# A change to a kernel

A Trainium2 kernel in raw Bass. Each change is traced through the code before it is run; then its result is given, and at the end why.

## The inputs

From the reference program:

~~~python
D_MODEL = 1024
BATCH = 1
SEQ = 1024
DEPTH = 2
DEC_BATCH = 8
DEC_SEQ = 16
PAST_LEN = 1024
CHUNK = 64
N_MIXERS = 2
N_ATT_LAYERS = (DEPTH + 1) // 2
N_MLP_LAYERS = DEPTH // 2
N_HEADS = 8
QK_NOPE_DIM = 128
QK_ROPE_DIM = 64
V_HEAD_DIM = 128
Q_LORA_RANK = 384
KV_LORA_RANK = 256
ROPE_THETA = 10000.0
Q_BLOCK = 128
SGU_CHUNK = 128
SGU_WIDTH = D_MODEL
SGU_GROUPS = 8
SGU_GROUP_DIM = SGU_WIDTH // SGU_GROUPS
D_FF = 4 * D_MODEL
EPS = 1e-6
kernel_name = 'hybrid_mla_chunkmlp_streaming_step'
_drawn_inputs = setup_inputs
def setup_inputs(seed: int = 0) -> dict:
    key = jax.random.key(seed)
    ks = iter(jax.random.split(key, 48))
    def nrm(shape, scale):
        return jax.random.normal(next(ks), shape, jnp.float32) * scale
    def gain(shape):
        return 1.0 + nrm(shape, 0.05)
    NA, NB = N_ATT_LAYERS, N_MLP_LAYERS
    return {
        'x_prompt': nrm((BATCH, SEQ, D_MODEL), 1.0),
        'x_sample': nrm((DEC_BATCH, DEC_SEQ, D_MODEL), 1.0),
        'cache_ckv': nrm((NA, DEC_BATCH, PAST_LEN, KV_LORA_RANK), 1.0),
        'cache_kpe': nrm((NA, DEC_BATCH, PAST_LEN, QK_ROPE_DIM), 1.0),
        'c_prompt': nrm((BATCH, D_MODEL), 1.0),
        'c_sample': nrm((DEC_BATCH, D_MODEL), 1.0),
        'ada_w': nrm((DEPTH, D_MODEL, 6 * D_MODEL), 0.5 * D_MODEL ** -0.5),
        'ada_b': nrm((DEPTH, 6 * D_MODEL), 0.02),
        'norm1_g': gain((DEPTH, D_MODEL)),
        'norm2_g': gain((DEPTH, D_MODEL)),
        'ffn_w1': nrm((DEPTH, D_MODEL, D_FF), D_MODEL ** -0.5),
        'ffn_w2': nrm((DEPTH, D_FF, D_MODEL), D_FF ** -0.5),
        'mla_w_in': nrm((NA, D_MODEL, Q_LORA_RANK + KV_LORA_RANK + QK_ROPE_DIM), D_MODEL ** -0.5),
        'mla_g_qa': gain((NA, Q_LORA_RANK)),
        'mla_g_kva': gain((NA, KV_LORA_RANK)),
        'mla_w_q_up': nrm((NA, Q_LORA_RANK, N_HEADS * (QK_NOPE_DIM + QK_ROPE_DIM)), Q_LORA_RANK ** -0.5),
        'mla_w_uk': nrm((NA, KV_LORA_RANK, N_HEADS, QK_NOPE_DIM), KV_LORA_RANK ** -0.5),
        'mla_w_uv': nrm((NA, KV_LORA_RANK, N_HEADS, V_HEAD_DIM), KV_LORA_RANK ** -0.5),
        'mla_g_qn': gain((NA, QK_NOPE_DIM)),
        'mla_g_qr': gain((NA, QK_ROPE_DIM)),
        'mla_g_kn': gain((NA, QK_NOPE_DIM)),
        'mla_g_kr': gain((NA, QK_ROPE_DIM)),
        'mla_w_o': nrm((NA, N_HEADS * V_HEAD_DIM, D_MODEL), (N_HEADS * V_HEAD_DIM) ** -0.5),
        'cm_w_in': nrm((NB, D_MODEL, 2 * SGU_WIDTH), D_MODEL ** -0.5),
        'cm_g_v': gain((NB, SGU_WIDTH)),
        'cm_w_s': nrm((NB, SGU_GROUPS, SGU_CHUNK, SGU_CHUNK), SGU_CHUNK ** -0.5),
        'cm_b_s': gain((NB, SGU_GROUPS, SGU_CHUNK)),
        'cm_w_o': nrm((NB, SGU_WIDTH, D_MODEL), SGU_WIDTH ** -0.5),
    }
def setup_inputs(seed=0):
    import zlib
    import numpy as np
    out = dict(_drawn_inputs(seed))
    spreads = {}
    factors = {'cache_ckv': 3.66,
     'cache_kpe': 6.95,
     'mla_g_qa': 8.0,
     'mla_g_qn': 8.0,
     'mla_g_qr': 8.0,
     'mla_g_kn': 8.0,
     'cm_b_s': 5.901}
    for name, (base, spread) in spreads.items():
        noise = np.random.default_rng([zlib.crc32(name.encode()), seed]).standard_normal(out[name].shape)
        drawn = base * np.exp(spread * noise) if base else spread * noise
        out[name] = __import__('jax').numpy.asarray(drawn.astype(out[name].dtype))
    for name, factor in factors.items():
        out[name] = (out[name] * factor).astype(out[name].dtype)
    return out
~~~

## The kernel

This version passes the check below. Parts that the changes do not touch are left out, as marked.

~~~python
from contextlib import ExitStack
import numpy as np
import concourse.bass as bass
from concourse import mybir
F32 = mybir.dt.float32
F32R = mybir.dt.float32r
BF16 = mybir.dt.bfloat16
ALU = mybir.AluOpType
ACT = mybir.ActivationFunctionType
AX = mybir.AxisListType
P = 128
D = 1024
KT = D // P
SEQ = 1024
NB = 8
TS = 16
TT = SEQ // P + 1
NTOK = TT * P
SAMPLE = TT - 1
# ... lines 20 to 45 left out
    def sem(self, name):
        sem = self.nc.alloc_semaphore(f"{self.name}_{name}")
        Phase.semaphores.append(sem)
        return sem
    def sems(self, name, n):
        return [self.sem(f"{name}{i}") for i in range(n)]
class Steps:
    def __init__(self, eng, sem):
        self.eng, self.sem, self.n, self.base = eng, sem, 0, 0
    def then(self, ins):
        self.n += 1
        ins.then_inc(self.sem, 1)
    def done(self):
        self.eng.wait_ge(self.sem, self.base + self.n)
    def run(self, ins):
        self.then(ins)
        self.done()
# ... lines 63 to 66 left out
def f(ap):
    return ap.bitcast(F32)
# ... lines 69 to 98 left out
    rows = io["mod"][layer].rearrange("b (s j n) -> s j b n", j=4, n=n)
# ... lines 100 to 144 left out
        mod_tab_in, mod_w_used, mod_step = ph.sem("mod_tab_in"), ph.sem("mod_w_used"), ph.sem("mod_step")
# ... lines 146 to 158 left out
        stored = ph.sems("stored", 2)
# ... lines 160 to 452 left out
def prompt_attention_phase(nc, psum, io, ident, c_silu, cqT, ckvT, krT):
    PAIRS = H // 2
# ... lines 455 to 466 left out
    before = [sum(len(c) for c in chunks[:n]) for n in range(N + 1)]
    C = before[N]
    assert C % 2 == 0
    with Phase(nc, "patt") as ph:
# ... lines 471 to 507 left out
        s_ready = ph.sem("s_ready")
# ... lines 509 to 516 left out
        stored = ph.sems("stored", 2)
        gg_ready = ph.sem("gg_ready")
        mod_w_in, mod_tab_in = ph.sem("mod_w_in"), ph.sem("mod_tab_in")
        mod_w_used = ph.sem("mod_w_used")
# ... lines 521 to 525 left out
        with nc.Block() as block:
# ... lines 527 to 534 left out
                def load_mod_w(p, i):
                    sp.wait_ge(mod_w_used, p * 4 + (i + 1))
                    sp.dma_start(mod_w[:], io["ada_w_att"][p * 2 + i // 2, i % 2]).then_inc(mod_w_in, 16)
# ... lines 538 to 671 left out
            def _(dve):
                def tile(p, t, step):
# ... lines 674 to 676 left out
                    for j in range(2):
# ... lines 678 to 680 left out
                        last = dve.scalar_tensor_tensor(q_tok[:, s, j, :], q[:, 0:DN], rs[:, s, j:j + 1], gg[:],
# ... lines 682 to 879 left out
        q_ready, sq_ready, ss_ready, r_ready = ph.sem("q_ready"), ph.sem("sq_ready"), ph.sem("ss_ready"), ph.sem("r_ready")
# ... lines 881 to 883 left out
        lat_f_ready, wide_ready, s_raw, done = ph.sem("lat_f_ready"), ph.sem("wide_ready"), ph.sem("s_raw"), ph.sem("done")
# ... lines 885 to 1031 left out
def sample_attention_phase(nc, psum, io, ident, wuk, qe, qrT, s_new):
    T = PAST // P
    CW = 384
    LAST = D - 2 * CW
    KEYS = PAST + TS
    PT, SB = 7, 6
    with Phase(nc, "satt") as ph:
# ... lines 1039 to 1065 left out
        sq_ready = ph.sem("sq_ready")
# ... lines 1067 to 1070 left out
        s_ready = ph.sem("s_ready")
# ... lines 1072 to 1080 left out
        out_raw, out_ready, stored = ph.sem("out_raw"), ph.sem("out_ready"), ph.sem("stored")
# ... lines 1082 to 1092 left out
        with nc.Block() as block:
# ... lines 1094 to 1295 left out
            def _(pe):
# ... lines 1297 to 1328 left out
                def after(b, slot):
# ... lines 1330 to 1376 left out
SF = 2
SLABS = FT // SF
GT = 3
GN = NTOK // GT
# ... lines 1381 to 1387 stand in the diff
PAIRS = TT // 2
FIRST, SECOND = (0, 1, 2, 6), (3, 4, 5, 7)
A11, A12, A22, A21, S1, S2, S4 = range(7)
S3 = A21
B11, B21, B22, T1, T2, B12, T4 = range(7)
T3 = B12
P2, P3, P4, P7, P1, P6, P5 = range(7)
FACTORS = {P1: (A11, B11), P2: (A12, B21), P3: (S4, B22), P4: (A22, T4), P5: (S1, T1), P6: (S2, T2), P7: (S3, T3)}
JOBS = (P1, P6, P2, P3, P7, P4, P5)
READ, EVICTED = JOBS[0::2], JOBS[1::2]
N_READ, N_EVICT, N_JOBS = 4 * PAIRS + 2, 3 * PAIRS, 7 * PAIRS + 2
# ... lines 1399 to 1411 stand in the diff
    if t == SAMPLE:
        return PAIRS
    return (FIRST if t in FIRST else SECOND).index(t)
class Half:
    def __init__(self, nc, ph, layer):
        def sb(name, kb, shape, dt=F32):
            return place(nc, f"half{layer}_{name}", kb, shape, dt)
        self.layer = layer
# ... lines 1420 to 1434 left out
        self.acc = sb("acc", w, [P, PAIRS, 7, 512])
        self.acc8 = sb("acc8", w + 56, [P, D])
        def both(name, kb, shape):
            return sb(f"{name}_raw", kb, shape), sb(f"{name}_lo", kb, shape, F32R)
        s_raw, s_lo = both("s012", 206, [P, 3, 7, P])
# ... lines 1440 to 1442 left out
        self.s_raw = [s_raw[:, j] for j in range(3)] + [s3_raw[:], s8_raw[:]]
        self.s_lo = [s_lo[:, j] for j in range(3)] + [s3_lo[:], s8_lo[:]]
        self.s_hi = [sb(f"s_hi{j}", kb, [P, 7 if j < PAIRS else 3, P], F32R)
                     for j, kb in enumerate((136, 139.5, 174, 154, 144.5))]
        self.w1_raw, self.w1_lo = zip(*(both(f"w1_{i}", 146 + 4 * i, [P, KT, P]) for i in range(SF)))
        self.w1_hi = [sb(f"w1_hi{i}", 162 + 4 * i, [P, KT, P], F32R) for i in range(SF)]
        self.w2_raw, self.w2_lo = both("w2", 178, [P, 7, 512])
        self.w2_hi = sb("w2_hi", 192, [P, 7, 512], F32R)
        self.upd = [sb(f"upd{i}", kb, [P, 512]) for i, kb in enumerate((170, 172))]
        self.gates = [sb("gate_prompt", 184, [P, D]), sb("gate_sample", 198, [P, D])]
        self.makes_mod = layer == 0
# ... lines 1454 to 1456 left out
        def sem(name):
            return ph.sem(f"{name}{layer}")
        def sems(name, n):
            return ph.sems(f"{name}{layer}_", n)
# ... lines 1461 to 1464 left out
        self.gated, self.x_ready, self.x_stored = sem("gated"), sem("x_ready"), sems("x_stored", 2)
# ... lines 1466 to 1469 left out
        self.w1_in, self.w2_in, self.gates_in = sems("w1_in", SF), sem("w2_in"), sem("gates_in")
        self.w1_hi_ready, self.w1_ready = sem("w1_hi_ready"), sem("w1_ready")
        self.t_ready, self.w2_hi_ready, self.w2_ready = sem("t_ready"), sem("w2_hi_ready"), sem("w2_ready")
        self.hid_ready, self.relu_ready = sem("hid_ready"), sem("relu_ready")
# ... lines 1474 to 1481 stand in the diff
    def hidden_parts(self, u):
        i, n = u % 2, u // 2
        if n < 2:
            return [self.s012[:, :, ((A11, A21), (A12, A22))[i][n], :]]
        s3 = self.s_raw[3]
        return [s3[:, A11:A21 + 1:A21 - A11, :] if i == 0 else s3[:, A12:A22 + 1, :], self.s_raw[PAIRS][:, i, :]]
    def rows(self, t):
        if t == SAMPLE:
            return self.acc8[:]
        c = 0 if t in FIRST else 2
        return self.acc[:, pair_of(t), c:c + 2, :].rearrange("p a n -> p (a n)")
# ... lines 1493 to 1518 left out
        def sem(name):
            return ph.sem(f"gate_{name}")
# ... lines 1521 to 1539 left out
def w_slot(n):
# ... lines 1541 to 1550 left out
def mlp_stages(nc, psum, io, ident, c_silu):
    layer_io = ((io["x"], io["x_mid"]), (io["x_mid"], io["y"]))
    mixT = io["mixT"].rearrange("k p n -> p k n")
    mod_psum = psum[:, MOD_BANK, 0:FFN_N]
    LAST = SLABS - 1
    with Phase(nc, "mlp") as ph, nc.Block() as block:
        first, second, g = Half(nc, ph, 0), Half(nc, ph, 1), Gate(nc, ph)
        power_set = ph.sem("power_set")
        @block.sync
        def _(sp):
# ... lines 1561 to 1581 left out
            def load_w2(a, s):
                for i, slots in enumerate(((B11, B12), (B21, B22))):
                    for half in range(2):
                        sp.dma_start(a.w2_raw[:, slots[half], :],
                                     io["w2"][a.layer, s * SF + i, :, half * 512:half * 512 + 512]).then_inc(a.w2_in, 16)
            def load_mod_w(a, s, q):
                sp.dma_start(a.mod_w[:], io["ada_w_ffn"][s, q // 2, :, (q % 2) * MQ:(q % 2 + 1) * MQ, :]
# ... lines 1589 to 1601 stand in the diff
# ... lines 1602 to 1625 left out
            def next_w1(a, s):
                sp.wait_ge(a.hid_ready, s * U + U)
                for i in range(SF):
                    load_w1(a, s + 1, i)
# ... lines 1630 to 1638 left out
            def load_w(n):
                half, k = n // KT, n % KT
                if w_before(n) >= 0:
                    sp.wait_ge(g.w_ready, w_before(n) + 1)
                sp.dma_start(g.raw[w_slot(n)][:], io["cm_w_in"][k, :, (1 - half) * D:(2 - half) * D]
                             ).then_inc(g.raw_in[w_slot(n)], 16)
# ... lines 1645 to 1666 left out
# ... lines 1667 to 1694 stand in the diff
            load_w(6)
            load_w(7)
# ... lines 1697 to 1708 left out
            for b in range(NB):
                rows = slice(b * TS, (b + 1) * TS)
# ... lines 1711 to 1753 left out
# ... lines 1754 to 1761 stand in the diff
        def _(act):
# ... lines 1763 to 1785 left out
            def split_w1(a, s, i):
                act.wait_ge(a.w1_in[i], s * 16 + 16)
                act.activation(a.w1_hi[i][:], a.w1_raw[i][:], ACT.Copy).then_inc(a.w1_hi_ready, 1)
# ... lines 1789 to 1794 left out
            def relu(a, s, u):
                act.wait_ge(a.hid_ready, s * U + (u + 1))
                h = psum[:, H_BANK + u % H_BANKS, 0:GN].rearrange("p (g n) -> p g n", n=P)
                g0 = 0
                for x in a.hidden_parts(u):
                    g1 = g0 + (x.shape[1] if len(x.shape) == 3 else 1)
                    last = act.activation(x, h[:, g0:g1, :] if len(x.shape) == 3 else h[:, g0, :], ACT.Relu)
                    g0 = g1
                last.then_inc(a.relu_ready, 1)
            def split_s(a, s, j):
                act.wait_ge(a.sum_ready if j < 3 else a.sum3_ready, s + 1)
                act.activation(a.s_hi[j][:], a.s_raw[j], ACT.Copy).then_inc(a.s_hi_ready, 1)
            def evict(a, s, j, first):
                for m, product in enumerate(EVICTED):
                    n = 7 * j + JOBS.index(product)
                    act.wait_ge(a.f_ready, s * N_JOBS + (n + 1))
                    if first:
                        out = a.acc[:, j, product, :]
# ... lines 1813 to 1819 stand in the diff
            def out_evicts(a, s, first):
                evict(a, s, 0, first)
                if first:
                    act.wait_ge(a.x_stored[1], 16 * (TT // 2))
# ... lines 1824 to 1830 left out
            def hidden(a, s):
                relu(a, s, 0)
                relu(a, s, 1)
                split_w2(a, s)
                relu(a, s, 2)
                split_w2_sums(a, s)
                relu(a, s, 3)
                inner(a, s)
# ... lines 1839 to 1846 left out
            def plain_slab(a, s):
                relu(a, s, 0)
                relu(a, s, 1)
                split_w2(a, s)
# ... lines 1851 to 1859 stand in the diff
                    act.activation(a.s_hi[j][:, 0:n], a.s_raw[j][:, 0:n], ACT.Copy).then_inc(a.s_hi_ready, 1)
                if s < LAST:
                    for i in range(SF):
# ... lines 1863 to 1950 left out
            for n in range(5, KT):
# ... lines 1952 to 1958 stand in the diff
# ... lines 1959 to 2006 left out
        def _(pool):
# ... lines 2008 to 2021 left out
            def add(a, s, n):
                part = a.acc[:, n // 3, EVICTED[n % 3], :]
                pool.wait_ge(a.evicted, s * N_EVICT + (n + 1))
                pool.wait_ge(a.added, s * N_EVICT + (n + 1) - N_EVICT)
                pool.tensor_tensor(part, part, a.upd[n % UPDS][:], ALU.add).then_inc(a.added, 1)
            def sums_3(a, s):
# ... lines 2028 to 2062 stand in the diff
            pool.memset(g.power, -0.5).then_inc(power_set, 1)
# ... lines 2064 to 2069 left out
            with pool.Fori(1, FAST) as s:
                sums_3(first, s)
# ... lines 2072 to 2085 stand in the diff
            pool.memset(g.ws[64:, 0, :, 0:64], 0.0).then_inc(g.ws_ready, 1)
# ... lines 2087 to 2096 left out
            for t in range(TT):
                rms(second, step, t)
            sums_3(second, 0)
            with pool.Fori(1, FAST) as s:
                sums_3(second, s)
# ... lines 2102 to 2109 stand in the diff
                return t.rearrange("p (a n) -> p a n", a=2)
            def split_wo(a, k):
                dve.wait_ge(a.wo_hi_ready, k + 1)
                dve.tensor_tensor(a.w_lo[:, k, :], a.w_raw[k % len(a.w_raw)][:], f(a.w_hi[:, k, :]), ALU.subtract
# ... lines 2114 to 2132 left out
            def norm(a, t):
# ... lines 2134 to 2141 left out
                dve.tensor_tensor(h, h, a.shift_t[:], ALU.add).then_inc(a.h_ready, 1)
            def split_hT(a, t):
                for half in range(2):
                    dve.wait_ge(a.hT_hi_ready, 2 * t + half + 1)
# ... lines 2146 to 2155 stand in the diff
                    dve.wait_ge(a.t_ready, s + 1)
                dve.tensor_tensor(a.w2_lo[:, slots, :], a.w2_raw[:, slots, :], f(a.w2_hi[:, slots, :]), ALU.subtract
                                  ).then_inc(a.w2_ready, 1)
            def w2_sums(a, s, step):
# ... lines 2160 to 2164 left out
                dve.tensor_tensor(w[:, T4, :], w[:, B21, :], w[:, T2, :], ALU.subtract).then_inc(a.t_ready, 1)
            def square(a, s, u):
                dve.wait_ge(a.relu_ready, s * U + (2 + u + 1))
# ... lines 2168 to 2191 stand in the diff
                    else:
                        dve.wait_ge(a.read, s * N_READ + (4 * j + m + 1 - N_READ))
                        dve.tensor_tensor(acc, acc, bank, ALU.add).then_inc(a.read, 1)
# ... lines 2195 to 2229 stand in the diff
                dve.wait_ge(a.mod_w_used, s * 4 + 4)
                dve.wait_ge(a.mod_tab_in, s * 16 + 16)
                dve.wait_ge(a.mod_stored, s * 64 + 64)
                mod_finish(dve, step, a.mod[:], mod_psum, a.mod_tab[:, BIAS, :], a.mod_tab).then_inc(a.mod_ready, 1)
            def steps(a, s):
                step = Steps(dve, a.dve_step)
# ... lines 2236 to 2296 stand in the diff
                        update(a, slot - 1)
# ... lines 2298 to 2309 left out
                step = steps(a, 0)
                w2_sums(a, 0, step)
# ... lines 2312 to 2317 stand in the diff
                inner(a, 0, step)
                outputs(a, 0, True)
            def gate_norm(t):
# ... lines 2321 to 2328 left out
                scale, shift = (g.first_scale, g.first_shift) if t < 2 else (g.scale_t, g.shift_t)
# ... lines 2330 to 2352 left out
            def gated(t):
                dve.wait_ge(g.mix_raw, t + 1)
                dve.wait_ge(g.z_ready, z_done(t, 3))
                for i in range(G):
                    u = g.z[:, t % 2, i * P:(i + 1) * P]
                    last = dve.scalar_tensor_tensor(u, psum[:, 6 + i // 4, (i % 4) * P:(i % 4 + 1) * P],
# ... lines 2359 to 2365 left out
            with dve.Fori(1, FAST) as s:
# ... lines 2367 to 2376 stand in the diff
                    split_w(v // 2 - 1)
# ... lines 2378 to 2381 left out
                if v == 14:
# ... lines 2383 to 2388 stand in the diff
            gate_hT(1)
# ... lines 2390 to 2413 left out
            with dve.Fori(1, FAST) as s:
# ... lines 2415 to 2424 stand in the diff
# ... lines 2425 to 2431 left out
            def product(a, t):
# ... lines 2433 to 2437 left out
            def transposes(a, t):
# ... lines 2439 to 2441 left out
                for k in range(KT):
                    mm = pe.transpose(psum[:, k // 4, (k % 4) * P:(k % 4 + 1) * P],
# ... lines 2444 to 2453 stand in the diff
                             a.hT[0][:, k, n * GN:(n + 1) * GN], a.hT[1][:, k, n * GN:(n + 1) * GN],
                             k == 0, k == KT - 1)
                mm.then_inc(a.hid_ready, 1)
            def mod_part(a, s, q):
                pe.wait_ge(a.mod_w_in, s * 64 + 16 * (q + 1))
                if q == 0:
                    pe.wait_ge(a.mod_ready, s + 1)
                mod_products(pe, mod_psum, c_silu, a.mod_w, q * MQ, MQ, FFN_N, q == 0, q == 3
                             ).then_inc(a.mod_w_used, 1)
            def product_of(a, bank, j, s_slot, w_slot, first, last):
                return mm3(pe, psum[:, bank, :], a.s_hi[j][:, s_slot, :], a.s_lo[j][:, s_slot, :],
                           a.w2_hi[:, w_slot, :], a.w2_lo[:, w_slot, :], first, last)
            def free_bank(a, s, n):
                j, place = n // 7, n % 7
                if place % 2:
# ... lines 2469 to 2499 stand in the diff
                t, half = ORDER[s - FAST][v // 2], v % 2
                j = pair_of(t)
                if v == 0:
                    pe.wait_ge(a.w2_ready, s * 2 + 2)
# ... lines 2504 to 2525 stand in the diff
# ... lines 2526 to 2536 left out
                hidden(a, 0, 3)
                pe.wait_ge(a.hT_ready, 2 * TT)
# ... lines 2539 to 2545 stand in the diff
# ... lines 2546 to 2553 left out
            def gate_product(t, n):
                part = n // 2
# ... lines 2556 to 2588 left out
# ... lines 2589 to 2603 stand in the diff
# ... lines 2604 to 2636 left out
def build_program(nc, io):
    Phase.semaphores = []
    with ExitStack() as ctx:
        psum = ctx.enter_context(nc.psum_tensor("psum", [P, 8, 512], F32))
        ident = ctx.enter_context(nc.sbuf_tensor("ident", [P, P], F32))
# ... lines 2642 to 2675 left out
    def rows(w):
        return w.reshape(-1, P, w.shape[-1])
    ada_w = a("ada_w")
    def steps(w, n):
        return w.reshape(2, HK, P, -1, 4 * n).transpose(3, 0, 2, 1, 4)
# ... lines 2681 to 2722 left out
    half = DR // 2
# ... lines 2724 to 2754 left out
~~~

## The check

Each version is built for the chip and then run in the instruction-level simulator with its race detector on. The run must end, and the outputs must be finite and agree with the reference within bounds. A version can fail by a data race, a semaphore race, a deadlock, NaN or inf, wrong values, a read of memory that it has not written, or a refusal by the build. The simulator fills memory that was never written with NaN and refuses most reads of bytes that still belong to an earlier tile.

## Change 1, to the kernel above

~~~diff
--- before.py
+++ after.py
@@ -1381,7 +1381,7 @@
 U = SF * GT
 V = 2 * TT
 F_BANKS, UPDS = 4, 2
-RING = (2, 3, 4, 5, 0)
+BANKS = (2, 3, 4, 5, 0, 6, 7) * 3 + (2, 3, 4, 5, 0, 2, 3, 4, 5)
 H_BANK, F_BANK, MOD_BANK, H_BANKS = 6, 2, 1, 2
 N_TAB = 3
 CHUNKS = (2, 3, 0, 1)
@@ -1399,13 +1399,14 @@
 PLAIN = 2
 FAST = SLABS - PLAIN
 N_S = PAIRS + 1
-SUMS_T, SUMS_S, SUMS_S3 = 3, 3, 4
+SUMS_T, SUMS_S, SUMS_S3 = 3, 2, 4
 N_STEPS = SUMS_T + SUMS_S
 ADDED = FAST * N_EVICT
+JOINS = 6
 MQ = 2
 ORDER = ([t for pair in zip(FIRST, SECOND) for t in pair] + [SAMPLE], list(range(TT)))
-def bank_of(n):
-    return RING[n % len(RING)]
+def bank_before(n):
+    return max((m for m in range(n) if BANKS[m] == BANKS[n]), default=-1)
 def plain_bank(n):
     return F_BANK + n % F_BANKS
 def pair_of(t):
@@ -1474,8 +1475,8 @@
         self.sq_ready, self.sum_ready, self.sum3_ready = sem("sq_ready"), sem("sum_ready"), sem("sum3_ready")
         self.s_hi_ready, self.s_ready, self.f_ready = sem("s_hi_ready"), sem("s_ready"), sem("f_ready")
         self.read, self.evicted, self.dve_step = sem("read"), sem("evicted"), sem("dve_step")
-        self.joined, self.merged = sem("joined"), sem("merged")
-        self.upd_ready, self.added, self.stored = sem("upd_ready"), sem("added"), sems("stored", 3)
+        self.joined, self.scaled = sem("joined"), sem("scaled")
+        self.out_ready, self.added, self.stored = sem("out_ready"), sem("added"), sems("stored", 3)
         if self.makes_mod:
             self.mod_w_in, self.mod_tab_in, self.mod_w_used = sem("mod_w_in"), sem("mod_tab_in"), sem("mod_w_used")
             self.mod_ready, self.mod_stored, self.mod_step = sem("mod_ready"), sem("mod_stored"), sem("mod_step")
@@ -1589,13 +1590,13 @@
                              ).then_inc(a.mod_w_in, 16)
             def load_mod_tab(a, s):
                 sp.dma_start(a.mod_tab[:], mod_tables(io["ada_tab_ffn"][s], FFN_N)).then_inc(a.mod_tab_in, 16)
-            def later_mod_w(a, s):
-                for q in range(1, 4):
-                    sp.wait_ge(a.mod_w_used, s * 4 + q)
-                    load_mod_w(a, s, q)
-            def next_mod(a, s):
+            def later_mod_w(a, s, q):
+                sp.wait_ge(a.mod_w_used, s * 4 + q)
+                load_mod_w(a, s, q)
+            def next_mod_w(a, s):
                 sp.wait_ge(a.mod_w_used, s * 4 + 4)
                 load_mod_w(a, s + 1, 0)
+            def next_mod_tab(a, s):
                 store_mod(a, s)
                 load_mod_tab(a, s + 1)
             def store_mod(a, s):
@@ -1667,28 +1668,33 @@
             load_mod_w(a, 0, 0)
             load_mod_tab(a, 0)
             with sp.Fori(0, FAST) as s:
+                later_mod_w(a, s, 1)
+                later_mod_w(a, s, 2)
                 next_w1(a, s)
-                later_mod_w(a, s)
-                next_mod(a, s)
+                later_mod_w(a, s, 3)
+                next_mod_w(a, s)
                 next_w2(a, s)
+                next_mod_tab(a, s)
+            later_mod_w(a, FAST, 1)
+            later_mod_w(a, FAST, 2)
+            next_w1(a, FAST)
             load_gates(a)
-            next_w1(a, FAST)
-            later_mod_w(a, FAST)
-            next_mod(a, FAST)
+            later_mod_w(a, FAST, 3)
+            next_mod_w(a, FAST)
             plain_w2(a, FAST)
+            next_mod_tab(a, FAST)
+            later_mod_w(a, LAST, 1)
+            later_mod_w(a, LAST, 2)
             sp.wait_ge(a.hid_ready, U * SLABS)
             load_w(0)
             load_w(1)
             load_table(sp, g.first_scale, io["mod"], 1, SCALE1, 0, g.first_tab_in)
             load_table(sp, g.first_shift, io["mod"], 1, SHIFT1, 0, g.first_tab_in)
-            for n in (2, 3):
-                load_w(n)
-                sp.wait_ge(a.mod_w_used, LAST * 4 + n - 1)
-                load_mod_w(a, LAST, n - 1)
+            load_w(2)
+            load_w(3)
+            later_mod_w(a, LAST, 3)
             load_gate_x(0)
             load_gate_x(1)
-            sp.wait_ge(a.mod_w_used, LAST * 4 + 3)
-            load_mod_w(a, LAST, 3)
             load_w(4)
             load_w(5)
             store_mod(a, LAST)
@@ -1754,8 +1760,8 @@
             with sp.Fori(0, FAST) as s:
                 next_w1(a, s)
                 next_w2(a, s)
+            next_w1(a, FAST)
             load_gates(a)
-            next_w1(a, FAST)
             plain_w2(a, FAST)
             wait_stored(sp, a)
         @block.scalar
@@ -1813,7 +1819,7 @@
                     else:
                         act.wait_ge(a.added, s * N_EVICT + (3 * j + m + 1 - UPDS))
                         out = a.upd[(3 * j + m) % UPDS][:]
-                    act.activation(out, psum[:, bank_of(n), :], ACT.Copy).then_inc(a.evicted, 1)
+                    act.activation(out, psum[:, BANKS[n], :], ACT.Copy).then_inc(a.evicted, 1)
             def split_next_w1(a, s, i):
                 act.wait_ge(a.hid_ready, s * U + U)
                 split_w1(a, s + 1, i)
@@ -1851,9 +1857,9 @@
                 act.activation(a.w2_hi[:, B12, :], a.w2_raw[:, B12, :], ACT.Copy).then_inc(a.w2_hi_ready, 1)
                 relu(a, s, 2)
                 relu(a, s, 3)
-                relu(a, s, 4)
                 for j in range(N_S):
                     if j == 3:
+                        relu(a, s, 4)
                         relu(a, s, 5)
                     n = A21 + 1 if j < PAIRS else 2
                     act.wait_ge(a.sq_ready, s * U + (4 if j < 3 else U))
@@ -1952,7 +1958,7 @@
                 split_w(n)
             act.wait_ge(g.ss_ready, 2)
             gate_hT(0)
-            act.wait_ge(first.added, ADDED + V * PLAIN)
+            act.wait_ge(first.out_ready, V * PLAIN + 1)
             gate_hT(1)
             wait_stored(act, first)
             for n in range(8, 12):
@@ -2028,35 +2034,40 @@
                 x, x8 = a.s_raw[3], a.s_raw[PAIRS]
                 step = Steps(pool, a.pool_step)
                 step.base = TT + s * SUMS_S3
+                pool.wait_ge(a.sq_ready, s * U + U - 1)
+                step.then(pool.tensor_tensor(x[:, S3, :], x[:, A21, :], x[:, A11, :], ALU.subtract))
                 pool.wait_ge(a.sq_ready, s * U + U)
-                step.run(pool.tensor_tensor(x[:, S1, :], x[:, A21, :], x[:, A22, :], ALU.add))
-                step.then(pool.tensor_tensor(x[:, S3, :], x[:, A21, :], x[:, A11, :], ALU.subtract))
+                step.run(pool.tensor_tensor(x[:, S2, :], x[:, S3, :], x[:, A22, :], ALU.add))
                 step.then(pool.tensor_tensor(x8[:, 2, :], x8[:, 0, :], x8[:, 1, :], ALU.add))
-                step.run(pool.tensor_tensor(x[:, S2, :], x[:, S1, :], x[:, A11, :], ALU.subtract))
+                step.run(pool.tensor_tensor(x[:, S1, :], x[:, S2, :], x[:, A11, :], ALU.add))
                 pool.tensor_tensor(x[:, S4, :], x[:, A12, :], x[:, S2, :], ALU.subtract).then_inc(a.sum3_ready, 1)
             def join(a):
                 pool.wait_ge(a.added, ADDED)
                 pool.wait_ge(a.read, FAST * N_READ)
                 for j in range(PAIRS):
-                    for n, (out, x) in enumerate(((P2, P1), (P6, P1), (P4, P7), (P4, P6))):
-                        if n == 3:
-                            pool.wait_ge(a.joined, 4 * j + 3)
-                        pool.tensor_tensor(a.acc[:, j, out, :], a.acc[:, j, out, :], a.acc[:, j, x, :], ALU.add
-                                           ).then_inc(a.joined, 1)
-            def plain_add(a, n):
-                v = n % V
-                part = a.rows(ORDER[n // V][v // 2])[:, (v % 2) * 512:(v % 2) * 512 + 512]
-                pool.wait_ge(a.upd_ready, n + 1)
-                if n < V:
-                    pool.wait_ge(a.merged, v // 4 + 1)
+                    c = a.acc[:, j]
+                    pool.tensor_tensor(c[:, P6, :], c[:, P6, :], c[:, P1, :], ALU.add).then_inc(a.joined, 1)
+                    pool.tensor_tensor(c[:, P2, :], c[:, P2, :], c[:, P1, :], ALU.add).then_inc(a.joined, 1)
+                    pool.wait_ge(a.joined, JOINS * j + 1)
+                    pool.tensor_tensor(c[:, P5, :], c[:, P5, :], c[:, P6, :], ALU.add).then_inc(a.joined, 1)
+                    pool.tensor_tensor(c[:, P4, :], c[:, P4, :], c[:, P7, :], ALU.add).then_inc(a.joined, 1)
+                    pool.wait_ge(a.joined, JOINS * j + 4)
+                    rest = c[:, P3:P7 + 1:P7 - P3, :]
+                    pool.tensor_tensor(rest, rest, c[:, P5:P5 + 1, :].to_broadcast([P, 2, 512]), ALU.add
+                                       ).then_inc(a.joined, 1)
+                    pool.tensor_tensor(c[:, P4, :], c[:, P4, :], c[:, P6, :], ALU.add).then_inc(a.joined, 1)
+            def scale(a, t):
+                if t == 0:
+                    pool.wait_ge(a.gates_in, 16 * (1 + NB))
+                pool.wait_ge(a.out_ready, V + 2 * t + 2)
+                pool.tensor_tensor(a.rows(t), a.rows(t), a.gates[0][:], ALU.mult).then_inc(a.scaled, 1)
+            def store(a, t):
+                if t < SAMPLE:
+                    pool.wait_ge(a.scaled, t + 1)
                 else:
-                    pool.wait_ge(a.added, ADDED + V)
-                pool.tensor_tensor(part, part, a.upd[n % UPDS][:], ALU.add).then_inc(a.added, 1)
-                if n // V == PLAIN - 1 and v % 2 == 1:
-                    t = v // 2
-                    pool.wait_ge(a.added, ADDED + n + 1)
-                    pool.wait_ge(a.x_stored[t % 2], 16 * ((TT + 1 - t % 2) // 2))
-                    pool.dma_start(layer_io[a.layer][1][t], a.rows(t), accum_op=ALU.add).then_inc(a.stored[min(t, 2)], 16)
+                    pool.wait_ge(a.out_ready, PLAIN * V + 1)
+                pool.wait_ge(a.x_stored[t % 2], 16 * ((TT + 1 - t % 2) // 2))
+                pool.dma_start(layer_io[a.layer][1][t], a.rows(t), accum_op=ALU.add).then_inc(a.stored[min(t, 2)], 16)
             for a in (first, second):
                 pool.sem_inc(a.added, N_EVICT)
                 pool.memset(a.power, -0.5).then_inc(power_set, 1)
@@ -2072,14 +2083,14 @@
                 for n in range(N_EVICT):
                     add(first, s, n)
             join(first)
-            for v in range(V * (PLAIN - 1)):
-                plain_add(first, v)
-            for v in range(V):
-                plain_add(first, V * (PLAIN - 1) + v)
-                if v == 11:
+            for t in range(SAMPLE):
+                scale(first, t)
+                store(first, t)
+                if t == 5:
                     rms(g, gate_step, 0)
-                if v == 13:
+                if t == 6:
                     rms(g, gate_step, 1)
+            store(first, SAMPLE)
             pool.memset(g.ws[:, 1], 0.0).then_inc(g.ws_zero, 1)
             pool.wait_ge(g.ws_in, 16)
             pool.wait_ge(g.ws_zero, 1)
@@ -2102,8 +2113,10 @@
                 for n in range(N_EVICT):
                     add(second, s, n)
             join(second)
-            for v in range(V * PLAIN):
-                plain_add(second, v)
+            for t in range(SAMPLE):
+                scale(second, t)
+                store(second, t)
+            store(second, SAMPLE)
         @block.vector
         def _(dve):
             def halves(t):
@@ -2146,10 +2159,11 @@
                     part = (slice(None), slice(4 * half, 4 * half + 4), tokens(t))
                     dve.tensor_tensor(a.hT[1][part], psum[:, half, :].rearrange("p (k n) -> p k n", k=4),
                                       f(a.hT[0][part]), ALU.subtract).then_inc(a.hT_ready, 1)
+            def split_w1_part(a, s, i, k0, k1):
+                dve.wait_ge(a.w1_hi_ready, s * SF + (i + 1))
+                return dve.tensor_tensor(a.w1_lo[i][:, k0:k1], a.w1_raw[i][:, k0:k1], f(a.w1_hi[i][:, k0:k1]), ALU.subtract)
             def split_w1(a, s, i):
-                dve.wait_ge(a.w1_hi_ready, s * SF + (i + 1))
-                dve.tensor_tensor(a.w1_lo[i][:], a.w1_raw[i][:], f(a.w1_hi[i][:]), ALU.subtract
-                                  ).then_inc(a.w1_ready, 1)
+                split_w1_part(a, s, i, 0, KT).then_inc(a.w1_ready, 1)
             def split_w2(a, s, n, slots, sums=True):
                 dve.wait_ge(a.w2_hi_ready, s * 2 + (n + 1))
                 if sums:
@@ -2168,24 +2182,26 @@
                 for x in a.hidden_parts(u):
                     last = dve.tensor_tensor(x, x, x, ALU.mult)
                 last.then_inc(a.sq_ready, 1)
-            def sums_012(a, s, step):
+            def sums_012(a, s, step, part):
                 def x(slot):
                     return a.s012[:, :, slot, :]
-                dve.wait_ge(a.sq_ready, s * U + 4)
-                step.run(dve.tensor_tensor(x(S1), x(A21), x(A22), ALU.add))
-                step.then(dve.tensor_tensor(x(S3), x(A21), x(A11), ALU.subtract))
-                step.run(dve.tensor_tensor(x(S2), x(S1), x(A11), ALU.subtract))
-                dve.tensor_tensor(x(S4), x(A12), x(S2), ALU.subtract).then_inc(a.sum_ready, 1)
+                dve.wait_ge(a.sq_ready, s * U + (3 + part))
+                if part == 0:
+                    step.then(dve.tensor_tensor(x(S3), x(A21), x(A11), ALU.subtract))
+                else:
+                    step.run(dve.tensor_tensor(x(S2), x(S3), x(A22), ALU.add))
+                    dve.tensor_tensor(x(S1), x(S2), x(A11), ALU.add)
+                    dve.tensor_tensor(x(S4), x(A12), x(S2), ALU.subtract).then_inc(a.sum_ready, 1)
+            def split_s_part(a, s, j, n0, n1):
+                dve.wait_ge(a.s_hi_ready, s * N_S + (j + 1))
+                return dve.tensor_tensor(a.s_lo[j][:, n0:n1], a.s_raw[j][:, n0:n1], f(a.s_hi[j][:, n0:n1]), ALU.subtract)
             def split_s(a, s, j, n=7):
-                n = n if j < PAIRS else (3 if n == 7 else 2)
-                dve.wait_ge(a.s_hi_ready, s * N_S + (j + 1))
-                dve.tensor_tensor(a.s_lo[j][:, 0:n], a.s_raw[j][:, 0:n], f(a.s_hi[j][:, 0:n]), ALU.subtract
-                                  ).then_inc(a.s_ready, 1)
+                split_s_part(a, s, j, 0, n).then_inc(a.s_ready, 1)
             def read(a, s, j, first, places=range(4)):
                 for m in places:
                     product = READ[m]
                     n = 7 * j + JOBS.index(product)
-                    acc, bank = a.acc[:, j, product, :], psum[:, bank_of(n), :]
+                    acc, bank = a.acc[:, j, product, :], psum[:, BANKS[n], :]
                     dve.wait_ge(a.f_ready, s * N_JOBS + (n + 1))
                     if first:
                         dve.tensor_copy(acc, bank).then_inc(a.read, 1)
@@ -2195,35 +2211,29 @@
             def read_8(a, s, first):
                 for half in range(2):
                     n = 7 * PAIRS + half
-                    acc, bank = a.acc8[:, half * 512:half * 512 + 512], psum[:, bank_of(n), :]
+                    acc, bank = a.acc8[:, half * 512:half * 512 + 512], psum[:, BANKS[n], :]
                     dve.wait_ge(a.f_ready, s * N_JOBS + (n + 1))
                     if first:
                         dve.tensor_copy(acc, bank).then_inc(a.read, 1)
                     else:
                         dve.wait_ge(a.read, s * N_READ + (4 * PAIRS + half + 1 - N_READ))
                         dve.tensor_tensor(acc, acc, bank, ALU.add).then_inc(a.read, 1)
-            def merge(a, step, j):
-                if j == 0:
-                    dve.wait_ge(a.gates_in, 16 * (1 + NB))
-                    dve.wait_ge(a.read, FAST * N_READ)
-                acc = a.acc8[:] if j == PAIRS else a.acc[:, j, 0:4, :].rearrange("p (t a) n -> p t (a n)", t=2)
-                if j < PAIRS:
-                    dve.wait_ge(a.joined, 4 * j + 4)
-                    step.run(dve.tensor_tensor(a.acc[:, j, P5, :], a.acc[:, j, P5, :], a.acc[:, j, P6, :], ALU.add))
-                    rest = a.acc[:, j, P3:P7 + 1:P7 - P3, :]
-                    step.run(dve.tensor_tensor(rest, rest, a.acc[:, j, P5:P5 + 1, :].to_broadcast([P, 2, 512]), ALU.add))
-                    gate = a.gates[0][:].unsqueeze(1).to_broadcast([P, 2, D])
-                else:
-                    gate = a.gates[1][:]
-                dve.tensor_tensor(acc, acc, gate, ALU.mult).then_inc(a.merged, 1)
             def output(a, s, v):
                 n = (s - FAST) * V + v
                 t, half = ORDER[s - FAST][v // 2], v % 2
                 dve.wait_ge(a.f_ready, FAST * N_JOBS + n + 1)
-                dve.wait_ge(a.added, ADDED + max(n - UPDS + 1, 0))
-                dve.tensor_tensor(a.upd[n % UPDS][:], psum[:, plain_bank(n), :],
-                                  a.gates[int(t == SAMPLE)][:, half * 512:half * 512 + 512], ALU.mult
-                                  ).then_inc(a.upd_ready, 1)
+                if s == LAST:
+                    dve.wait_ge(a.out_ready, V)
+                elif t == SAMPLE:
+                    dve.wait_ge(a.read, FAST * N_READ)
+                else:
+                    dve.wait_ge(a.joined, JOINS * (pair_of(t) + 1))
+                part = a.rows(t)[:, half * 512:half * 512 + 512]
+                dve.tensor_tensor(part, part, psum[:, plain_bank(n), :], ALU.add).then_inc(a.out_ready, 1)
+            def scale_8(a):
+                dve.wait_ge(a.gates_in, 16 * (1 + NB))
+                dve.wait_ge(a.out_ready, PLAIN * V)
+                dve.tensor_tensor(a.acc8[:], a.acc8[:], a.gates[1][:], ALU.mult).then_inc(a.out_ready, 1)
             def finish_mod(a, s):
                 step = Steps(dve, a.mod_step)
                 step.base = s * 2
@@ -2236,61 +2246,64 @@
                 step.base = s * N_STEPS
                 return step
             def hidden(a, s, step):
+                split_w1(a, s, 1)
                 square(a, s, 0)
                 square(a, s, 1)
                 w2_sums(a, s, step)
                 split_w2(a, s, 0, slice(0, T1))
                 square(a, s, 2)
+                sums_012(a, s, step, 0)
                 split_w2(a, s, 1, slice(T1, 7))
                 square(a, s, 3)
                 inner(a, s, step)
             def inner(a, s, step):
-                sums_012(a, s, step)
+                sums_012(a, s, step, 1)
                 for j in range(3):
                     split_s(a, s, j)
                 square(a, s, 4)
                 square(a, s, 5)
             def outputs(a, s, first):
-                read(a, s, 0, first, range(3))
-                split_s(a, s, 3)
-                read(a, s, 0, first, range(3, 4))
+                read(a, s, 0, first)
                 read(a, s, 1, first, range(2))
-                split_s(a, s, PAIRS)
+                split_s_part(a, s, 3, 0, 4)
                 read(a, s, 1, first, range(2, 4))
-                read(a, s, 2, first, range(1))
-                split_w1(a, s + 1, 0)
-                read(a, s, 2, first, range(1, 4))
-                split_w1(a, s + 1, 1)
-                read(a, s, 3, first)
+                split_s_part(a, s, 3, 4, 7).then_inc(a.s_ready, 1)
+                read(a, s, 2, first, range(2))
+                split_s(a, s, PAIRS, 3)
+                read(a, s, 2, first, range(2, 4))
+                split_w1_part(a, s + 1, 0, 0, KT // 2)
+                read(a, s, 3, first, range(2))
+                split_w1_part(a, s + 1, 0, KT // 2, KT).then_inc(a.w1_ready, 1)
+                read(a, s, 3, first, range(2, 4))
                 read_8(a, s, first)
                 if a.makes_mod:
                     finish_mod(a, s)
-            def plain_hidden(a, s, between):
+            def plain_hidden(a, s):
+                split_w1(a, s, 1)
                 square(a, s, 0)
                 square(a, s, 1)
                 split_w2(a, s, 0, slice(0, T1), False)
                 split_w2(a, s, 1, slice(B12, B12 + 1), False)
                 square(a, s, 2)
-                between(0)
                 square(a, s, 3)
-                between(1)
                 for j in range(3):
                     split_s(a, s, j, 4)
                 square(a, s, 4)
                 square(a, s, 5)
-                for j in range(3, N_S):
-                    split_s(a, s, j, 4)
-            def merging_slab(a, s):
-                step = steps(a, FAST)
-                plain_hidden(a, s, lambda j: merge(a, step, j))
+            def last_splits(a, s, v):
+                if v == 1:
+                    split_s(a, s, 3, 4)
+                if v == 3:
+                    split_s(a, s, PAIRS, 2)
+            def joining_slab(a, s):
+                plain_hidden(a, s)
                 for v in range(V):
                     output(a, s, v)
-                    if v in (1, 5, 9):
-                        merge(a, step, 2 + v // 4)
-                    if v in (10, 12):
-                        split_w1(a, s + 1, (v - 10) // 2)
-                    if a.makes_mod and v == 14:
-                        finish_mod(a, s)
+                    last_splits(a, s, v)
+                    if v == 12:
+                        split_w1(a, s + 1, 0)
+                if a.makes_mod:
+                    finish_mod(a, s)
             def project_steps(a, start):
                 for slot in range(start, TT):
                     if slot >= 1:
@@ -2312,6 +2325,7 @@
                 split_w2(a, 0, 0, slice(0, T1))
                 square(a, 0, 1)
                 square(a, 0, 2)
+                sums_012(a, 0, step, 0)
                 split_hT(a, SAMPLE)
                 split_w2(a, 0, 1, slice(T1, 7))
                 square(a, 0, 3)
@@ -2367,10 +2381,11 @@
                 step = steps(first, s)
                 hidden(first, s, step)
                 outputs(first, s, False)
-            merging_slab(first, FAST)
-            plain_hidden(first, LAST, lambda n: None)
+            joining_slab(first, FAST)
+            plain_hidden(first, LAST)
             for v in range(V):
                 output(first, LAST, v)
+                last_splits(first, LAST, v)
                 if v in (1, 3):
                     split_w(v // 2)
                 if v in (6, 8):
@@ -2383,6 +2398,7 @@
                     finish_mod(first, LAST)
                 if v == 16:
                     gate_norm(1)
+            scale_8(first)
             gate_hT(0)
             split_w(6)
             split_w(7)
@@ -2415,10 +2431,12 @@
                 step = steps(a, s)
                 hidden(a, s, step)
                 outputs(a, s, False)
-            merging_slab(a, FAST)
-            plain_hidden(a, LAST, lambda n: None)
+            joining_slab(a, FAST)
+            plain_hidden(a, LAST)
             for v in range(V):
                 output(a, LAST, v)
+                last_splits(a, LAST, v)
+            scale_8(a)
         @block.tensor
         def _(pe):
             def product_half(a, t, half):
@@ -2444,10 +2462,14 @@
                                       a.h[:, t % 2, k * P:(k + 1) * P], ident[:])
                     if k % 4 == 3:
                         mm.then_inc(a.hT_raw, 1)
-            def hidden(a, s, u):
+            def hidden(a, s, u, after=False):
                 i, n = u % 2, u // 2
                 if n == 0:
                     pe.wait_ge(a.w1_ready, s * SF + (i + 1))
+                if after and u == 0:
+                    pe.wait_ge(a.evicted, s * N_EVICT - 3)
+                if after and u == 1:
+                    pe.wait_ge(a.read, s * N_READ - 6)
                 pe.wait_ge(a.relu_ready, s * U + (u + 1))
                 for k in range(KT):
                     mm = mm3(pe, psum[:, H_BANK + u % H_BANKS, 0:GN], a.w1_hi[i][:, k, :], a.w1_lo[i][:, k, :],
@@ -2469,31 +2491,30 @@
                     pe.wait_ge(a.evicted, s * N_EVICT + (3 * j + place // 2 + 1))
                 else:
                     pe.wait_ge(a.read, s * N_READ + (4 * j + place // 2 + 1))
-            def seven(a, s, j):
-                if a.makes_mod:
-                    mod_part(a, s, j)
+            def seven(a, s, j, parts):
+                if a.makes_mod and j in parts:
+                    mod_part(a, s, parts.index(j) + 4 - len(parts))
                 pe.wait_ge(a.s_ready, s * N_S + (j + 1))
                 for place, product in enumerate(JOBS):
                     n = 7 * j + place
-                    if n >= len(RING):
-                        free_bank(a, s, n - len(RING))
+                    if bank_before(n) >= 0:
+                        free_bank(a, s, bank_before(n))
+                    elif BANKS[n] == H_BANK:
+                        pe.wait_ge(a.relu_ready, s * U + (U + H_BANKS))
                     s_slot, w_slot = FACTORS[product]
-                    product_of(a, bank_of(n), j, s_slot, w_slot, True, True).then_inc(a.f_ready, 1)
+                    product_of(a, BANKS[n], j, s_slot, w_slot, True, True).then_inc(a.f_ready, 1)
             def eighth(a, s):
                 pe.wait_ge(a.s_ready, s * N_S + N_S)
                 for half, terms in enumerate((((0, B11), (1, B21)), ((2, B22), (0, T3)))):
                     n = 7 * PAIRS + half
-                    free_bank(a, s, n - len(RING))
+                    free_bank(a, s, bank_before(n))
                     for i, (s_slot, w_slot) in enumerate(terms):
-                        mm = product_of(a, bank_of(n), PAIRS, s_slot, w_slot, i == 0, i == 1)
+                        mm = product_of(a, BANKS[n], PAIRS, s_slot, w_slot, i == 0, i == 1)
                     mm.then_inc(a.f_ready, 1)
-            def outputs(a, s, first):
+            def outputs(a, s, parts):
                 pe.wait_ge(a.w2_ready, s * 2 + 2)
-                if not first:
-                    pe.wait_ge(a.evicted, s * N_EVICT)
-                    pe.wait_ge(a.read, s * N_READ)
                 for j in range(PAIRS):
-                    seven(a, s, j)
+                    seven(a, s, j, parts)
                 eighth(a, s)
             def output(a, s, v):
                 n = (s - FAST) * V + v
@@ -2504,22 +2525,27 @@
                 if n == 0:
                     pe.wait_ge(a.evicted, FAST * N_EVICT)
                     pe.wait_ge(a.read, FAST * N_READ)
-                if a.makes_mod and v in (2, 5, 8, 11):
-                    mod_part(a, s, (v - 2) // 3)
+                if a.makes_mod and v in (4, 12):
+                    mod_part(a, s, 2 + v // 12)
                 pe.wait_ge(a.s_ready, s * N_S + (3 if j < 3 else N_S))
                 if n >= F_BANKS:
-                    pe.wait_ge(a.upd_ready, n - F_BANKS + 1)
+                    pe.wait_ge(a.out_ready, n - F_BANKS + 1)
                 s_slots = (0, 1) if t == SAMPLE or t in FIRST else (A21, A22)
                 for i, w_slot in enumerate(((B11, B21), (B12, B22))[half]):
                     mm = product_of(a, plain_bank(n), j, s_slots[i], w_slot, i == 0, i == 1)
                 mm.then_inc(a.f_ready, 1)
+            def all_hidden(a, s, after):
+                for u in range(U):
+                    if a.makes_mod and u in (2, 4):
+                        mod_part(a, s, u // 2 - 1)
+                    hidden(a, s, u, after)
             def slab(a, s):
-                for u in range(U):
-                    hidden(a, s, u)
-                outputs(a, s, False)
+                all_hidden(a, s, True)
+                pe.wait_ge(a.evicted, s * N_EVICT)
+                pe.wait_ge(a.read, s * N_READ)
+                outputs(a, s, (1, 3))
             def plain_slab(a, s):
-                for u in range(U):
-                    hidden(a, s, u)
+                all_hidden(a, s, s == FAST)
                 for v in range(V):
                     output(a, s, v)
             def project_steps(a, start):
@@ -2539,7 +2565,7 @@
                 hidden(a, 0, 4)
                 hidden(a, 0, 5)
                 pe.wait_ge(a.gated, TT)
-                outputs(a, 0, True)
+                outputs(a, 0, (0, 1, 2, 3))
             def gate_T(t):
                 pe.wait_ge(g.h_ready, t + 1)
                 if t >= 1:
@@ -2589,15 +2615,14 @@
             with pe.Fori(1, FAST) as s:
                 slab(first, s)
             plain_slab(first, FAST)
-            for u in range(U):
-                hidden(first, LAST, u)
+            all_hidden(first, LAST, False)
             for v in range(V):
                 output(first, LAST, v)
                 if v == 16:
                     pe.wait_ge(first.mod_ready, SLABS + 1)
                     gate_T(0)
             gate_T(1)
-            pe.wait_ge(first.upd_ready, V * PLAIN)
+            pe.wait_ge(first.out_ready, V * PLAIN)
             pe.wait_ge(first.mod_ready, SLABS + 1)
             gate_product(0, 0)
             gate_product(1, 0)
~~~

### Trace

1. Hunks in diff order.
- `RING` becomes `BANKS`, 21 + 9 = 30 entries. `bank_before` is new, `SUMS_S` is 2, `JOINS` is 6.
- Semaphores: `merged` and `upd_ready` go; `scaled` and `out_ready` come.
- SP: mod weight, w1, w2, gate and table loads are reordered.
- ACT: `evict` uses `BANKS`; `relu(a, s, 4)` moves; the wait before `gate_hT(1)` changes.
- Pool: `sums_3` has a new formula and new waits; `join` has six adds; `plain_add` is replaced by `scale` and `store`.
- DVE: w1 and s splits are cut in parts, `sums_012` is in two parts, `merge` is gone, `output` adds into acc, `scale_8` is new.
- PE: hidden bank waits, `bank_before` waits, new `mod_part` places, `out_ready` waits.

2. Constants. TT = 9, PAIRS = 4, V = 18, U = 6, N_READ = 18, N_EVICT = 12, N_JOBS = 30. `BANKS` has 30 entries, so every job has one. Jobs 21 to 29 use 2,3,4,5,0,2,3,4,5.

3. Do banks 6 and 7 collide with the hidden products? The last job in bank 6 is n = 19 (j = 2, place 5), the evicted count 3*2+2+1 = 9, and the next slab's u = 0 waits `s * N_EVICT - 3`, which is (s-1)*12+9. The last job in bank 7 is n = 20 (place 6), read count 4*2+3+1 = 12, and u = 1 waits `s * N_READ - 6`, which is (s-1)*18+12. Both match. In the other direction, jobs 5 and 6 have no earlier job; job 5 waits `relu_ready` at s*U+8, and job 6 follows it on PE. Since `square` waits 2+u+1, the count starts at 2, so 8 means all six relus. Jobs 0 to 4 are covered in `slab` by the full `evicted` and `read` waits. For n = 26, `bank_before` is 21, place 0, a read job, so `free_bank` picks `read`.

4. Can PE and DVE block each other in the outputs? PE needs `s_ready` 4 only for j = 3; DVE gives it after the reads of j = 1, whose products need only 3. The fifth comes after two reads of j = 2. No cycle. The 0:4 part of `split_s_part` has no increment, but the 4:7 part on the same in-order queue has it.

5. w1 counts: `w1_ready` gets i = 0 of s+1 in `outputs` and i = 1 at the head of the next `hidden`. PE waits s*2+1 and s*2+2 in that order. The joining slab splits (LAST, 0) at v = 12, and `plain_hidden` takes (LAST, 1). The two initial splits of slab 0 lie in left-out lines.

6. Mod loads. For s = 0 PE has parts at j = 0..3; SP waits 1 and 2 before `next_w1`, and PE reaches j = 1 without needing new w1. For s >= 1 the parts fall at u = 2, u = 4, j = 1, j = 3; `parts.index(j) + 4 - len(parts)` gives 2 and 3. Plain slabs give 2 at v = 4 and 3 at v = 12. `next_mod_w` precedes the next slab's u = 2. `finish_mod(s)` comes before DVE needs anything of s+1, and its table was loaded by the previous trip's `next_mod_tab`. No cycle appears.

7. DVE `sums_012`. Slot S3 is A21. New values: S3 = A21-A11, S2 = S3+A22, S1 = S2+A11, S4 = A12-S2; these equal the old ones. Part 0 waits `sq_ready` 3 (A11, A12, A21 squared). Does part 1 read S3 too early, since part 0 uses `step.then`? Part 1 waits s*U+4, which is `square(3)`, issued on DVE after S3. ScalarE and VectorE are strict FIFO, so that increment comes after S3 finished. `step.run` then holds S1 and S4 until S2 is done. Two steps match `SUMS_S` = 2.

8. Pool `sums_3`, the same formula:
`pool.wait_ge(a.sq_ready, s * U + U - 1)`
`step.then(... x[:, S3, :], x[:, A21, :], x[:, A11, :] ...)`
`pool.wait_ge(a.sq_ready, s * U + U)`
`step.run(... x[:, S2, :], x[:, S3, :], x[:, A22, :] ...)`.
Does any wait stand between the write of S3 and its read? `then` only issues and increments `pool_step`. The middle wait is on `sq_ready`, raised by DVE. At s = 0 it needs 6, which is `square(5)` on DVE; that square waits relu and nothing of Pool. If DVE has already reached 6, Pool issues S3 and S2 back to back. The `done()` inside `run` comes after S2 is issued. The old code put `step.run` on S1 before the reads of S1, and this is the only read here without such a wait.

9. Is the same-engine order enough on Pool? The Trainium skill's GPSIMD page says completion does not hold back the next Pool instruction; the stale read it measured is across cores, and here each core reads its own partitions. On silicon this pair may therefore be ordered. The kernel, however, guards its other such pairs: `add` waits on Pool's own `added` from the previous slab, and `join` waits `JOINS * j + 1` before reading P6. The checker evidently wants a completion wait on one engine as well. For S3 to S2 none exists.

10. The rest of `sums_3`: x8 slot 2 is unread by the others; S1 reads S2 after `run`; S4 reads S2 likewise. Steps are S3, S2, x8, S1 = 4, which matches `SUMS_S3`.

11. `join`: P6 (1), P2 (2), wait 1, P5 += P6 (3), P4 += P7 (4), wait 4, then slots 1 and 3 += P5, P4 += P6. P7 is read before it changes, P5 is complete, and six increments are counted. Values match the old merge.

12. Outputs. For s = FAST `output` waits `joined` of its pair, or `read` for the sample tile; for LAST it waits `out_ready` 18, so no element is added twice without order. `scale(t)` waits 18+2t+2, the two LAST halves of tile t. `scale_8` waits 36 and makes 37, on which `store(SAMPLE)` waits. Multiplying the full sum by the gate equals the old distributed product. `rms(g, 0)` runs after `scale` 5 (DVE past v = 11) and `rms(g, 1)` after 6 (v = 13), before the gate norms at v = 13 and 16.

13. Gates stay live longer, at 184 and 198 KB. Which gate-phase tile lies over them is in left-out lines, so no verdict rests there.

14. Plain slab, ACT: relu 4 follows three splits that need only squares 0 to 3; PE u = 4 needs relu 2. No cycle. `last_splits` at v = 1 and 3 precede the first use of pair 3 at v = 12.

15. Weighing: banks, counts and algebra close. The Pool read of S3 in `sums_3` has no completion wait behind it, from the first slab on and on every schedule. The likely result is a data race report on `s_raw[3]` slot S3. The remaining doubt is whether the detector treats Pool's own order as sufficient; the waits around Pool's other pairs speak against that.

Verdict before the run: it fails with a data race (chance of passing: 17 in 100).

### Result

The version failed with a data race.

~~~text
RaceCondition: Single-core race (core 0)
READ(half0_s3_raw_6488) without proper synchronization with prior op WRITE(half0_s3_raw_6488) which is Pool instruction #398, but this READ is only synchronized with Pool instructions through #397.
Prior Instruction I-8293 :  PL TensorTensor wait:S[mlp_sq_ready0]>=5 out=[dt.float32@half0_s3_raw_6488_set+384:[[896, 128], [1, 128]]] in=[dt.float32@half0_s3_raw_6488_set+384:[[896, 128], [1, 128]], dt.float32@half0_s3_raw_6488_set:[[896, 128], [1, 128]]] op=AluOpType.subtract  update:S[mlp_pool_step0]++1
Current Instruction I-8295 :  PL TensorTensor wait:S[mlp_sq_ready0]>=6 out=[dt.float32@half0_s3_raw_6488_set+640:[[896, 128], [1, 128]]] in=[dt.float32@half0_s3_raw_6488_set+384:[[896, 128], [1, 128]], dt.float32@half0_s3_raw_6488_set+256:[[896, 128], [1, 128]]] op=AluOpType.add  update:S[mlp_pool_step0]++1
~~~

## Trying a fix

Step 8 found it: instruction I-8293 writes slot S3 (offset 384), and I-8295 reads it behind only `mlp_sq_ready0`>=6. A repair must wait for Pool's own `mlp_pool_step0` increment between them; `run` does so. DVE's part 1 already counts the later `square(3)`.

~~~diff
--- before.py
+++ after.py
@@ -2036,5 +2036,5 @@
                 step.base = TT + s * SUMS_S3
                 pool.wait_ge(a.sq_ready, s * U + U - 1)
-                step.then(pool.tensor_tensor(x[:, S3, :], x[:, A21, :], x[:, A11, :], ALU.subtract))
+                step.run(pool.tensor_tensor(x[:, S3, :], x[:, A21, :], x[:, A11, :], ALU.subtract))
                 pool.wait_ge(a.sq_ready, s * U + U)
                 step.run(pool.tensor_tensor(x[:, S2, :], x[:, S3, :], x[:, A22, :], ALU.add))
~~~

`run` makes Pool wait for `base + 1` before it issues the S2 add, so the S3 write is complete. The steps remain four, matching `SUMS_S3`, and the wait depends only on an instruction already issued, so it cannot deadlock. The remaining risk is a second fault hidden behind this early stop, such as the longer-lived gates against tiles in left-out lines; the printed counts of banks and joins close, which favours a pass. Chance of passing: 81 in 100.

The patched version passed the check.

The pass confirms the cause: `run` makes Pool wait for the S3 write before the S2 add. That cures the fault and gives up only Pool's freedom to issue past S3 unfinished. The "must" is too strong: forming S1 first, as before, also avoids the read. DVE's pair passed without an added wait, and the check asked for no other mending. The patched version was not run on a chip.

## Why change 1 failed

The message sets the rule: a read needs a wait or an explicit drain that covers the earlier write, even on one engine. Before the change only S1 and S2 were read by later sums, and `step.run` completed each of them first; S3 was a result that nothing in `sums_3` read, so `step.then` was enough for it.

On a chip the harm is unclear, since each Q7 core reads back only its own partitions here.

The trace in hindsight. Step 8 decided it, and step 9 gave the chip side with proper care. Two side remarks are false, and neither hides a fault. Step 4 says that the products of j = 1 need 3 of `s_ready`; `seven` waits for j + 1, which is 2. Step 6 says that `finish_mod(s)` comes before DVE needs anything of s+1; `outputs` and `joining_slab` split w1 of s+1 before `finish_mod`. The SP loads that w1 after waiting for only two mod parts of slab s, so no cycle follows.

The result settles the doubt in step 15: the detector does not accept Pool's own issue order. Step 7 closed the DVE twin through the later increment of `square(3)`, and the patched version passed with those DVE lines untouched, which bears that out. Step 9's reading of what the checker wants was a guess from the kernel's guards, and it proved right. Steps 5 and 13 left the first w1 splits and the gate overlays to left-out lines; the pass shows no fault there under the check.

To carry over. When a sum chain is reordered so that a result formerly only stored becomes the next instruction's operand, check that before the read stands an explicit drain, or a wait that counts the completion of the producer or of a later compute instruction on its engine. A wait on another engine's semaphore covers it only if that increment itself follows the producer's completion.
